# A change to a kernel

A Trainium2 kernel in raw Bass. Each change is traced through the code before it is run; then its result is given, and at the end why.

## The inputs

From the reference program:

~~~python
D_MODEL = 1024
BATCH = 1
SEQ = 256
DEPTH = 2
PLE_DIM = 256
D_MIX = D_MODEL
CONV_WIDTH = D_MIX // 4
CONV_GROUPS = 4
CONV_KERNEL = 31
SSD_WIDTH = D_MIX // 2
SSD_HEADDIM = 64
SSD_HEADS = SSD_WIDTH // SSD_HEADDIM
SSD_NGROUPS = 2
SSD_STATE = 128
SSD_CONV = 4
SSD_CHUNK = 128
MLA_HEADS = 4
MLA_NOPE_DIM = 64
MLA_ROPE_DIM = 32
MLA_V_DIM = D_MIX // 4 // MLA_HEADS
MLA_WIDTH = MLA_HEADS * MLA_V_DIM
MLA_Q_RANK = D_MODEL // 4
MLA_KV_RANK = D_MODEL // 8
ROPE_BASE = 10000.0
Q_BLOCK = 128
D_FF = 7 * D_MODEL // 2
N_EXPERTS = 8
TOP_K = 2
MOE_BLOCK = 128
N_DENSE = (DEPTH + 1) // 2
N_MOE = DEPTH // 2
CONV_IN = 2 * CONV_WIDTH
SSD_XBC = SSD_WIDTH + 2 * SSD_NGROUPS * SSD_STATE
IN_COLS = CONV_IN + SSD_WIDTH + SSD_XBC + SSD_HEADS + MLA_Q_RANK + MLA_KV_RANK + MLA_ROPE_DIM
RMS_EPS = 1e-6
LN_EPS = 1e-5
kernel_name = 'hybrid_conv_ssd_mla_moe_ple_trunk'
~~~

The reference program's inputs, by name, type and shape:

~~~text
x: float32 [1, 256, 1024]
p: float32 [2, 1, 256, 256]
positions: int32 [1, 256]
attn_norm_g: float32 [2, 1024]
w_in: float32 [2, 1024, 2472]
conv_dw_w: float32 [2, 31, 256]
conv_dw_b: float32 [2, 256]
conv_ln_g: float32 [2, 256]
conv_ln_b: float32 [2, 256]
ssd_conv_w: float32 [2, 4, 1024]
ssd_conv_b: float32 [2, 1024]
ssd_dt_bias: float32 [2, 8]
ssd_a_log: float32 [2, 8]
ssd_d: float32 [2, 8]
ssd_norm_g: float32 [2, 512]
mla_q_norm_g: float32 [2, 256]
mla_w_uq: float32 [2, 256, 384]
mla_kv_norm_g: float32 [2, 128]
mla_w_ukv: float32 [2, 128, 512]
w_out: float32 [2, 1024, 1024]
ffn_norm_g: float32 [2, 1024]
dense_w_gate: float32 [1, 1024, 3584]
dense_w_up: float32 [1, 1024, 3584]
dense_w_down: float32 [1, 3584, 1024]
moe_router: float32 [1, 1024, 8]
moe_w_gate: float32 [1, 8, 1024, 3584]
moe_w_up: float32 [1, 8, 1024, 3584]
moe_w_down: float32 [1, 8, 3584, 1024]
ple_norm_g: float32 [2, 1024]
ple_w_gate: float32 [2, 1024, 1024]
ple_w_proj: float32 [2, 256, 1024]
final_norm_g: float32 [1024]
~~~

## The kernel

This version passes the check below. Parts that the changes do not touch are left out, as marked.

~~~python
from contextlib import ExitStack
import numpy as np
import concourse.bass as bass
from concourse import mybir
F32 = mybir.dt.float32
F32R = mybir.dt.float32r
I32 = mybir.dt.int32
U32 = mybir.dt.uint32
ALU = mybir.AluOpType
ACT = mybir.ActivationFunctionType
AX = mybir.AxisListType
P = 128
D = 1024
KT = D // P
SEQ = 256
NT = SEQ // P
DEPTH = 2
# ... lines 18 to 25 left out
SCONV = 4
# ... lines 27 to 33 left out
QD = NOPE + ROPE
# ... lines 35 to 62 left out
HALF = CHUNK // 2
RUN = HALF // P
# ... lines 65 to 87 left out
    at, out = 0, {}
# ... lines 89 to 96 left out
CONST_AT, CONST_N = layout(CONST_PARTS)
LAYER_AT, LAYER_N = layout(LAYER_PARTS)
def trunk(nc, params, x, p, positions, w_in, w_uq, w_ukv, w_out, dense_g, dense_u, dense_d, router,
          moe_g, moe_u, moe_d, ple_g, ple_p, final_g, out):
    with ExitStack() as ctx:
        def sb(name, n, dt=F32):
            return ctx.enter_context(nc.sbuf_tensor(name, [P, n], dt))
        def sem(name):
            return ctx.enter_context(nc.semaphore(name))
        def shared(name, n, over, n_over):
            at = -(-nc.sbuf_base // 32) * 32
            buf = sb(name, n)
# ... lines 109 to 112 left out
        xs_b = sb("xs", NT * D)
# ... lines 114 to 116 left out
        par = sb("par", CONST_N + DEPTH * LAYER_N)
# ... lines 118 to 128 left out
        psum = ctx.enter_context(nc.psum_tensor("psum", [P, 8, 512], F32))
        h = h_b[:, :].rearrange("p (t d) -> p t d", t=NT)
        xs = xs_b[:, :].rearrange("p (t d) -> p t d", t=NT)
# ... lines 132 to 135 left out
        def lp(L, name, i=0, n=1):
            a = CONST_N + L * LAYER_N + LAYER_AT[name] + i
            return par[:, a:a + n]
        ident, tri, ones, group, iota = (const(n) for n in ("ident", "tri", "ones", "group", "iota"))
# ... lines 140 to 194 left out
        xg_hi = arena_b_r[:, 0:KT * P].rearrange("p (k s) -> p k s", k=KT)
        xg_lo = arena_b_r[:, KT * P:2 * KT * P].rearrange("p (k s) -> p k s", k=KT)
# ... lines 197 to 199 left out
        sg = gates_f[:, 0:D].rearrange("p (t c) -> p t c", t=2)
        hs = hs_f.rearrange("p (t c) -> p t c", t=2)
# ... lines 202 to 229 left out
        gfin = arena_a[:, 4 * SEQ:4 * SEQ + D]
# ... lines 231 to 243 left out
        rms = vt(2)
        rstd = vt(2)
# ... lines 246 to 271 left out
        loaded = [sem(f"loaded{s}") for s in range(SLOTS)]
        mloaded = [sem(f"mloaded{s}") for s in range(M_SLOTS)]
        ple_in = [sem(f"ple_in{c}") for c in range(4)]
        hi_ready, lo_ready, unit_used = sem("hi_ready"), sem("lo_ready"), sem("unit_used")
        x_hi_ready, y_hi_ready, conv_hi_ready, h_hi_ready, p_hi_ready = (sem(n) for n in (
            "x_hi_ready", "y_hi_ready", "conv_hi_ready", "h_hi_ready", "p_hi_ready"))
        moe_x_hi, heavy_h_hi = sem("moe_x_hi"), sem("heavy_h_hi")
        params_in, pos_in, wsmall_in = (sem(n) for n in ("params_in", "pos_in", "wsmall_in"))
# ... lines 280 to 285 stand in the diff
        h_ready, sumsq, ms_ready, rms_ready, xs_ready = (sem(n) for n in (
            "h_ready", "sumsq", "ms_ready", "rms_ready", "xs_ready"))
        conv_ready, csq_ready, chn_ready = (sem(n) for n in (
            "conv_ready", "csq_ready", "chn_ready"))
        (xtap_ready, xbc_ready, pads_ready) = (sem(n) for n in ("xtap_ready", "xbc_ready", "pads_ready"))
        (dtn_ready, dte_ready, dtu_ready, dtl_ready, nega_ready, adt_ready, acsd_ready, ea_ready,
         dec_ready, mix_ready, xdd_ready, ygz_ready, gss_ready, grm_ready, ytok_ready) = (
             sem(n) for n in ("dtn_ready", "dte_ready", "dtu_ready", "dtl_ready", "nega_ready", "adt_ready",
                              "acsd_ready", "ea_ready", "dec_ready", "mix_ready", "xdd_ready",
                              "ygz_ready", "gss_ready", "grm_ready", "ytok_ready"))
        (lss_ready, lrm_ready, qk_ready, score_ready, prob_ready, yT_ready) = (
            sem(n) for n in ("lss_ready", "lrm_ready", "qk_ready", "score_ready",
                             "prob_ready", "yT_ready"))
        (chosen_ready, dv_ready, ev_ready, flag_ready, sel_ready, selg_ready) = (sem(n) for n in (
            "chosen_ready", "dv_ready", "ev_ready", "flag_ready", "sel_ready", "selg_ready"))
        trig_arg, trig_ready = sem("trig_arg"), sem("trig_ready")
        dve_step, rstd_ready = sem("dve_step"), sem("rstd_ready")
        exact_ready = sem("exact_ready")
        class Banks:
            def __init__(self):
                self.full = [sem(f"full{b}") for b in range(8)]
                self.free = [sem(f"free{b}") for b in range(8)]
                self.count = [0] * 8
                self.uses = {}
            def fill(self, pe, name, b):
                if self.count[b]:
                    pe.wait_ge(self.free[b], self.count[b])
# ... lines 313 to 326 left out
        banks = Banks()
        g_full, g_free, u_full, u_free = (sem(n) for n in ("g_full", "g_free", "u_full", "u_free"))
        selgT_full, selgT_ready = sem("selgT_full"), sem("selgT_ready")
        lg_full, lg_free, lu_full, lu_free, lT_full, lT_ready = (sem(n) for n in (
            "lg_full", "lg_free", "lu_full", "lu_free", "lT_full", "lT_ready"))
        light_used, ld_full, lxg_full, lx_ready = (sem(n) for n in ("light_used", "ld_full", "lxg_full", "lx_ready"))
        yh_ready, yl_ready, lyh_ready, lyl_ready = (sem(n) for n in ("yh_ready", "yl_ready", "lyh_ready", "lyl_ready"))
        hT_full, hT_free, d_full, ysb_ready, sc_full, sc_free, xg_full, xg_free = (sem(n) for n in (
# ... lines 335 to 343 left out
        def after(k, s, n=1):
# ... lines 345 to 348 left out
        def body_of(i):
            return (START, 0) if isinstance(i, int) and i == 0 else (BODY, -LATER)
        def light_at(i, s):
            return (i, s - LATER) if s >= LATER else (i - 1, s - LATER + M_UNITS)
        def is_start(i, c):
            return isinstance(i, int) and i == 0 and c < LATER
        def ch_done(i, ch):
            return i * NCH + ch + 1
        def half_done(i, ch, half):
            return (i * NCH + ch) * 2 + half + 1
        def lT_done(i, n):
            return i * len(LIGHT_FILLS) + n + 1
        def hT_done(i, n):
            return i * HT_FILLS + n + 1
        def sc_done(i, n):
# ... lines 364 to 369 stand in the diff
        def d_done(i, half):
            return i * 2 + half + 1
        def turn_of(i, c):
# ... lines 373 to 448 left out
        def _(pe):
            mm, tr = nc.tensor.matmul, nc.tensor.transpose
# ... lines 451 to 467 left out
            def product(o, a, b, first, final):
                mm(o, a[0], b[0], start=first, stop=False)
                mm(o, a[0], b[1], start=False, stop=False)
                return mm(o, a[1], b[0], start=False, stop=final)
            def at(parts, *index):
                return tuple(x[index] for x in parts)
            ALLP = slice(None)
            xTp, pTp = (xT_hi, xT_lo), (pT_hi, pT_lo)
            def transpose_x(key, added=None, bank0=0, bs=range(4)):
                for b in bs:
                    o = banks.fill(pe, (key, b), bank0 + b)
                    for q in range(2):
                        for t in range(NT):
# ... lines 481 to 484 left out
                            if added:
                                last = tr(o[:, c:c + P], h[:, t, kt * P:kt * P + P], ident)
                            else:
                                last = mm(o[:, c:c + P], h[:, t, kt * P:kt * P + P], diag[:, t, :],
# ... lines 489 to 494 stand in the diff
                    pe.wait_ge(*xT_banks.pop(kt // 2))
            def channels_by_tokens(key, b):
                exact = EXACT[len(last_reader)]
                w = unit()
                o = banks.fill(pe, key, b)
                for m in range(2):
                    for kt in range(KT):
                        if exact:
                            if m == 0 and kt == 0:
                                pe.wait_ge(exact_ready, 2 * key[1] + 2)
                            last = mm(o[:, m * SEQ:m * SEQ + SEQ], w[:, kt, m * P:m * P + P], xT[kt],
                                      start=kt == 0, stop=kt == KT - 1)
                        else:
                            wait_xT(kt)
                            last = product(o[:, m * SEQ:m * SEQ + SEQ], at(w, ALLP, kt, slice(m * P, m * P + P)),
                                           at(xTp, ALLP, kt), kt == 0, kt == KT - 1)
# ... lines 511 to 539 left out
            def mixers(L):
# ... lines 541 to 567 left out
                for t in range(NT):
                    o = banks.fill(pe, ("kv", L, t), 4 + t)
                    mm(o, ckvT[:, t * P:t * P + P], wkv_b, start=True, stop=True).then_inc(
# ... lines 571 to 587 left out
                mm(o[:, 2 * SH:3 * SH], ones, adt[:, 0:SH], start=True, stop=True).then_inc(
# ... lines 589 to 672 left out
                mm(o, group, cacc.rearrange("p m s -> p (m s)"), start=True, stop=True).then_inc(
# ... lines 674 to 677 left out
                for t in range(NT):
                    for hd in range(MH):
                        c0 = (t * MH + hd) * VD
                        for b in range(t + 1):
                            last = mm(o[:, c0:c0 + VD], prT[t][:, hd, b, :], vs[:, b, hd, :], start=b == 0, stop=b == t)
                last.then_inc(banks.is_full(("pv", L)), 1)
                def gain_rows(half, b):
                    o = banks.fill(pe, ("gain", half), b)
                    for q in range(4):
                        last = mm(o[:, q * P:q * P + P], lp(L, "g_ffn", 4 * half + q).to_broadcast([P, P]), ident,
                                  start=True, stop=True)
                    last.then_inc(banks.is_full(("gain", half)), 1)
                if L == DEPTH - 1:
                    gain_rows(0, 3)
                def y_transposed(j, b):
                    key = ("yT", L, j)
                    o = banks.fill(pe, key, b)
                    for q in range(2):
                        m = 2 * j + q
# ... lines 697 to 702 stand in the diff
                o = banks.fill(pe, ("var", L), 5)
                mm(o, group, csq.rearrange("p m s -> p (m s)"), start=True, stop=True).then_inc(
                    banks.is_full(("var", L)), 1)
                if L == DEPTH - 1:
# ... lines 707 to 710 left out
                if L == DEPTH - 1:
# ... lines 712 to 714 left out
                for i, pair in enumerate(OUT_ORDER):
# ... lines 716 to 718 left out
                    elif i < 3:
# ... lines 720 to 796 left out
            for L in range(DEPTH):
                pe.wait_ge(xs_ready, 2 * (L + 1))
                transpose_x(("n", 3 * L))
                mixers(L)
# ... lines 801 to 806 stand in the diff
                    transpose_half(1, 1)
                    pe.wait_ge(*banks.taken(("pT", 1)))
                    pw = unit()
                    embedding(1, pw, 0, 0, 7)
                wait_xT(kt)
                for t in range(NT):
                    last = mm(lg[t][:, 0:NE], xr[kt][:, t * P:t * P + P], rt_v[:, kt, :], start=kt == 0, stop=kt == KT - 1)
# ... lines 814 to 819 left out
            mm(o[:, 0:3 * NE], tri_r[:, 0:P], counted[:, 0:3 * NE], start=True, stop=False)
            mm(o[:, 0:3 * NE], every, counted[:, 5 * NE:], start=False, stop=False)
            mm(o[:, 0:3 * NE], every, counted[:, 2 * NE:5 * NE], start=False, stop=True).then_inc(
# ... lines 823 to 826 left out
            for b in (6, 7):
                pe.wait_ge(banks.free[b], banks.count[b])
# ... lines 829 to 843 left out
            def scatter_heavy(n, b):
                t, half = divmod(n, 2)
                cols = slice(half * 512, half * 512 + 512)
                mm(psum[:, b, :], spread_of[0][:, t, :], heavy_y_hi[:, cols], start=True, stop=False)
                mm(psum[:, b, :], spread_of[0][:, t, :], heavy_y_lo[:, cols], start=False, stop=True).then_inc(sc_full, 1)
# ... lines 849 to 854 left out
            def spread(i, b=7):
# ... lines 856 to 860 left out
                for t in range(2 * NT):
                    last = tr(psum[:, b, t * P:t * P + P], selg[:, t, :], ident)
                last.then_inc(selgT_full, 1)
            def heavy_in(i, c):
# ... lines 865 to 867 left out
                    pe.wait_ge(lo_ready, turn_of(i, c) + 1)
                w = heavy_high(c), moe_low(ring_heavy(c, is_start(i, c)))
                if u == 0 and ch == 0 and kt % 2 == 0 and (kt % 4 == 0 or not is_start(i, c)):
# ... lines 871 to 880 stand in the diff
                            pe.wait_ge(ysb_ready, d_done(i - 1, b))
# ... lines 882 to 888 stand in the diff
                c = DOWN0 + j
                group, part = divmod(j, PARTS)
                pe.wait_ge(lo_ready, turn_of(i, c) + 1)
                w = heavy_high(c), moe_low(ring_heavy(c))
                for r, half, c0, n, a in pieces_of(part):
                    kt = RUN * group + r
                    ch, t = divmod(kt, 2 * RUN)
                    if j == 0 and c0 == 0 and r == 0:
                        pe.wait_ge(u_free, half_done(i, NCH - 1, half))
                    pe.wait_ge(hT_free, hT_done(i, HEAVY_FILLS.index((ch, t // 4 * 4, min(4, 2 * RUN - t // 4 * 4)))))
                    last = product(psum[:, half, c0:c0 + n], at((ehT_hi, ehT_lo), ALLP, kt), at(w, ALLP, slice(a, a + n)),
# ... lines 900 to 904 left out
            def light_in(i, c):
# ... lines 906 to 908 left out
                if c == 0:
                    pe.wait_ge(lx_ready, i + 1)
                if kt == 0 and u:
# ... lines 912 to 917 stand in the diff
                        a = half * HALF + b * 512
                        last = mm(psum[half * LIGHT:half * LIGHT + LIGHT, 4 + b, 0:n], xl[:, kt, :], w[:, a:a + n],
                                  start=kt == 0, stop=kt == KT - 1)
                last.then_inc((lg_full, lu_full)[u] if kt == KT - 1 else light_used, 1)
            def light_down(i, j, tail=False):
# ... lines 923 to 928 left out
                for r, half, c0, n, a in pieces_of(part):
                    kt = RUN * group + r
                    last = mm(psum[half * LIGHT:half * LIGHT + LIGHT, 2 if tail else 6, c0:c0 + n], elT(kt), w[:, a:a + n],
                              start=kt == 0, stop=kt == FKT - 1)
                last.then_inc(ld_full if j == M_DOWNS - 1 else light_used, 1)
            def heavy_hidden(i, r):
                ch, t0, n = HEAVY_FILLS[r]
                pe.wait_ge(u_free, half_done(i, ch, (t0 + n - 1) // RUN))
                later = not (isinstance(i, int) and i == 0)
                if r in (0, 4) and later:
                    pe.wait_ge(sc_free, sc_done(i - 1, {0: 3, 4: 7}[r]))
                elif r:
                    pe.wait_ge(hT_free, hT_done(i, r - 1))
                for q in range(n):
                    c = (t0 + q) * P
                    last = tr(psum[:, 7, q * P:q * P + P], sg_f[:, c:c + P], ident)
                last.then_inc(hT_full, 1)
            def light_hidden(i, f, b=6):
                ch, r, n = LIGHT_FILLS[f]
                pe.wait_ge(lu_free, ch_done(i, ch))
                for q in range(n):
                    last = tr(psum[:, b, q * P:q * P + P], light_s[:, (r + q) * P:(r + q + 1) * P], ident)
                last.then_inc(lT_full, 1)
            def beside(i, last=False):
                behind = not (isinstance(i, int) and i == 0)
                for k, s in body_of(i)[0]:
# ... lines 955 to 1000 left out
                    elif s == 41 and not last:
                        pe.wait_ge(sel_ready, i + 3)
                        pe.wait_ge(u_free, half_done(i, NCH - 1, 1))
# ... lines 1004 to 1031 left out
            for b in range(8):
                pe.wait_ge(banks.free[b], banks.count[b])
# ... lines 1034 to 1048 left out
            def last_x(half):
                transpose_x(("n", 3 * DEPTH - 1), lambda t, half: (sc_free, sc_done(n_iter - 1, 4 + 2 * half + t)), 4,
                            (2 * half, 2 * half + 1))
            pe.wait_ge(lyh_ready, n_iter)
            pe.wait_ge(sc_free, sc_done(n_iter - 1, 3))
            for t in range(NT):
                scatter_light(t, light_y_hi, LAST_SCATTER[2 * t:2 * t + 2], False)
            pe.wait_ge(lyl_ready, n_iter)
# ... lines 1057 to 1062 stand in the diff
                    w = after_unit(2 * half + i, HALF_K)
                    for t in range(NT):
                        o = banks.fill(pe, keys[t], bs[t]) if i == 0 else psum[:, bs[t], :]
                        for q in range(HALF_K):
                            kt = HALF_K * i + q
                            wait_xT(kt)
                            last = product(o, at(xTp, ALLP, kt, slice(t * P, t * P + P)), at(w, ALLP, q),
# ... lines 1070 to 1072 left out
                        elif half == 0 and t == 0:
# ... lines 1074 to 1110 left out
        def _(sp):
            def load(g, src, k, n):
                sp.dma_start(raw(g, k * n).rearrange("p (k n) -> p k n", k=k), src).then_inc(loaded[g % SLOTS], 16)
            for t in range(NT):
                sp.dma_start(h[:, t, :], x[0, t * P:t * P + P, :]).then_inc(x_in[t], 16)
            sp.dma_start(par[:, :], params).then_inc(params_in, 16)
            for g, u in enumerate(before_moe):
                if g >= SLOTS:
                    sp.wait_ge(*last_reader[g - SLOTS])
                load(g, *u)
            def moe_load(m, src):
                sp.dma_start(moe_raw(m).rearrange("p (k n) -> p k n", k=1), src).then_inc(mloaded[m % M_SLOTS], 16)
            sp.wait_ge(flag_ready, 1)
# ... lines 1124 to 1127 left out
            def beside(i, heavy, light_before, light):
                order_of, base = body_of(i)
                for n, (k, s) in enumerate(order_of):
                    if n < M_SLOTS and isinstance(i, int) and i == 0:
                        for s_old in range(n * CHUNK // UNIT, (n * CHUNK + CHUNK - 1) // UNIT + 1):
                            sp.wait_ge(*last_reader[N0 - 1 - (N0 - 1 - s_old) % SLOTS])
                    else:
                        sp.wait_ge(*reader_at(i, n - M_SLOTS))
# ... lines 1136 to 1142 left out
            sp.wait_ge(flag_ready, 2)
            before_last = sp.value_load(order[0:1, 0:1], min_val=PAIRS - 2, max_val=2 * PAIRS - 2)
            last_pair, n_iter = before_last + 1, before_last + 2
            with sp.Fori(PAIRS - 3, before_last) as before:
# ... lines 1147 to 1149 left out
            for j in range(M_DOWNS):
                sp.wait_ge(*tail_back(n_iter, j, M_SLOTS))
                moe_load(j - M_DOWNS, expert_unit(*last, DOWN0 + j))
            for c, (src, k, n) in enumerate(after_moe):
                covered = ((c + 1) * UNIT - 1) // CHUNK
                sp.wait_ge(*light_reader(n_iter - 1, M_UNITS - M_SLOTS + covered))
                sp.dma_start(after_raw(c).rearrange("p (k n) -> p k n", k=k), src).then_inc(ple_in[c], 16)
# ... lines 1157 to 1166 stand in the diff
        def _(pool):
            pool.dma_start(pos_i[:, :], positions).then_inc(pos_in, 16)
            for L in range(DEPTH):
# ... lines 1170 to 1181 left out
            pool.wait_ge(ygz_ready, DEPTH)
# ... lines 1183 to 1188 left out
            pool.wait_ge(*banks.taken((("n", 3 * DEPTH - 1), 0)))
            pool.dma_start(gfin, final_g.rearrange("(a n) -> a n", a=1).to_broadcast([P, D])).then_inc(gfin_in, 16)
        @block.scalar
        def _(act):
            A = nc.scalar.activation
            def split(g):
# ... lines 1195 to 1197 left out
                A(high(g, sizes[g]), raw(g, sizes[g]), ACT.Copy).then_inc(hi_ready, 1)
            def moe_split(i, c, m):
                act.wait_ge(*moe_landed(m, i))
                act.wait_ge(*high_reader(i, c))
                A(heavy_high(c), moe_raw(m), ACT.Copy).then_inc(hi_ready, 1)
# ... lines 1203 to 1208 left out
            def square(k, i, quarters):
                t, half, there = quarters[i]
                act.wait_ge(*there)
                if i == 3:
                    act.wait_ge(sumsq, 4 * k + 1)
                A((router_squares if k == 3 * DEPTH - 2 else squares)[i % 3], h[:, t, half * 512:half * 512 + 512], ACT.Square,
                  accum_out=ss[:, 2 * t + half:2 * t + half + 1]).then_inc(sumsq, 1)
            def norm(k, quarters, squared=0):
                if k:
                    warm_up()
                for i in range(squared, 4):
                    square(k, i, quarters)
                roots(k, quarters)
            def roots(k, quarters):
# ... lines 1223 to 1226 left out
                for t in range(NT):
                    half = [b for a, b, _ in quarters if a == t][1]
                    A(rms[:, t:t + 1], ss[:, 2 * t + half:2 * t + half + 1], ACT.Sqrt, scale=1.0 / D,
                      bias=ms[:, t:t + 1]).then_inc(rms_ready, 1)
# ... lines 1231 to 1237 left out
            def take_pT(L):
                o = banks.filled(act, ("pT", L))
                A(pT_hi[L], o.rearrange("p (k s) -> p k s", k=2), ACT.Copy).then_inc(p_hi_ready, 1)
            def park(half, t):
                o = banks.filled(act, ("pp", 1, half, t))
                a = (2 * half + t) * 512
                A(parking[:, a:a + 512], o, ACT.Copy).then_inc(banks.is_free(("pp", 1, half, t)), 1)
            def mixers(L):
# ... lines 1246 to 1263 left out
                A(lrm[:, 2:4], lss[:, 2:4], ACT.Sqrt, scale=1.0 / KVRANK, bias=eps_rms).then_inc(lrm_ready, 1)
                def take_xbc(j):
                    o = banks.filled(act, ("xbc", L, j))
                    for q in range(2):
                        m = 2 * j + q
                        A(xbcT[:, m, :], o[:, q * SEQ:q * SEQ + SEQ], ACT.Copy,
                          scale=lp(L, "sw", m * SCONV + SCONV - 1))
                    A(xpad[:, 2 * j:2 * j + 2, SCONV - 1:], o.rearrange("p (m s) -> p m s", m=2), ACT.Copy).then_inc(
# ... lines 1272 to 1282 left out
                A(ckvT, o[:, 0:SEQ], ACT.Copy, scale=lp(L, "kvg")).then_inc(banks.is_free(("ckvT", L)), 1)
# ... lines 1284 to 1292 left out
                for t in range(NT):
                    o = banks.filled(act, ("q", L, t))
                    A(qf[:, t, :, :], o[:, 0:MH * QD].rearrange("p (h d) -> p h d", h=MH), ACT.Copy).then_inc(
                        banks.is_free(("q", L, t)), 1)
                for t in range(NT):
                    o = banks.filled(act, ("kv", L, t)).rearrange("p (h d) -> p h d", h=MH)
                    A(kf[:, t, :, 0:NOPE], o[:, :, 0:NOPE], ACT.Copy)
                    A(vs[:, t, :, :], o[:, :, NOPE:], ACT.Copy).then_inc(banks.is_free(("kv", L, t)), 1)
# ... lines 1301 to 1305 left out
                for name, buf in (("qT", qT), ("kT", kT)):
                    for t in range(NT):
                        o = banks.filled(act, (name, L, t))
                        A(buf[0:QD, :, t * P:t * P + P], o[0:QD, :].rearrange("p (h s) -> p h s", h=MH),
                          ACT.Copy).then_inc(banks.is_free((name, L, t)), 1)
                o = banks.filled(act, ("btok", L))
                A(btok.rearrange("p g n -> p (g n)"), o[:, 0:SG * SN], ACT.Copy).then_inc(
# ... lines 1313 to 1331 left out
                for j in range(3):
                    o = banks.filled(act, ("prT", L, j))
                    A(prT_f[:, j * 512:(j + 1) * 512], o, ACT.Copy).then_inc(banks.is_free(("prT", L, j)), 1)
                o = banks.filled(act, ("st", L))
                A(st, o, ACT.Copy).then_inc(banks.is_free(("st", L)), 1)
# ... lines 1337 to 1344 left out
                A(grm, gss, ACT.Sqrt, scale=SG / SSDW, bias=eps_rms).then_inc(grm_ready, 1)
# ... lines 1346 to 1348 left out
                def take_yT(j):
                    o = banks.filled(act, ("yT", L, j))
                    for q in range(2):
                        m = 2 * j + q
                        last = A(yT_hi[:, m, :], o[:, q * SEQ:q * SEQ + SEQ], ACT.Copy,
                                 scale=lp(L, "sng", m) if j < 2 else 1.0)
# ... lines 1355 to 1363 left out
                for m in range(2):
                    last = A(csq[:, m, :], cacc[:, m, :], ACT.Silu, scale=lp(L, "lng", m), bias=lp(L, "lnb", m))
                last.then_inc(conv_hi_ready, 1)
                act.wait_ge(conv_hi_ready, 2 * L + 1)
                A(yT_hi[:, 6:8, :], csq, ACT.Copy).then_inc(conv_hi_ready, 1)
                if L == DEPTH - 1:
                    for half in range(2):
                        o = banks.filled(act, ("gain", half))
                        A(gain_of[half], o, ACT.Copy).then_inc(banks.is_free(("gain", half)), 1)
# ... lines 1373 to 1377 left out
            for L in range(DEPTH):
                f = NF + L * FRONT1
                if L == 0:
                    norm(0, [(t, half, (x_in[t], 16)) for t, half in quarters])
# ... lines 1382 to 1388 stand in the diff
                    split(L * FRONT1 + g)
                mixers(L)
                warm_up()
                o_added = [(t, half, banks.taken(("o", L, t, half))) for half in range(2) for t in range(NT)]
                for half in range(2):
                    for i in range(2):
                        square(3 * L + 1, 2 * half + i, o_added)
                    if L == 0:
                        take_xT(3 * L + 1, L, "g_ffn", (2 * half, 2 * half + 1))
                    else:
                        o = banks.filled(act, (("n", 3 * L + 1), 2 * half))
                        for q in range(2):
                            last = A(xr[4 * half + q], o[:, q * SEQ:q * SEQ + SEQ], ACT.Copy, scale=lp(L, "g_ffn", 4 * half + q))
# ... lines 1402 to 1407 left out
                if L == 0:
                    act.wait_ge(rstd_ready, 1)
                    h_done = [(t, half, banks.taken(("d", t, half))) for t, half in quarters]
                    for c in range(EXPERT_UNITS):
                        cb = c // 4
                        if c < 4 * NCB and c % 4 == 1:
                            for t in range(NT):
# ... lines 1415 to 1417 left out
                                A(dsg[:, t, :], o, ACT.Silu, scale=rstd[:, t:t + 1]).then_inc(banks.is_free(("g", cb, t)), 1)
                        if c < EXPERT_UNITS - 1:
                            split(f + c + LEAD)
                        if (4 < c < 4 * NCB and c % 4 == 1) or c == 4 * NCB:
                            for t in range(NT):
                                o = banks.filled(act, ("hT", cb - 1, t))
                                A(hT_hi[:, 4 * cb - 4:4 * cb, t * P:t * P + P],
                                  o.rearrange("p (k s) -> p k s", k=4), ACT.Copy).then_inc(h_hi_ready, 1)
                else:
# ... lines 1427 to 1437 left out
                    def first_heavy(half):
                        act.wait_ge(xg_full, half + 1)
                        A(xg_hi[:, 4 * half:4 * half + 4, :],
                          psum[:, (6, 7)[half], :].rearrange("p (k s) -> p k s", k=4), ACT.Copy).then_inc(moe_x_hi, 1)
                    def first_light():
                        act.wait_ge(lxg_full, 1)
                        A(xl_f, psum[:, 5, :], ACT.Copy).then_inc(lx_ready, 1)
                    def take_rows(i, part):
# ... lines 1446 to 1448 left out
                        A(xl_next.rearrange("p (k s) -> p k s", k=KT)[:, kts, :], o[:, :, P:], ACT.Copy).then_inc(
                            moe_x_hi, 1)
                    def next_light(i):
                        act.wait_ge(moe_x_hi, xg_done(i, 3))
                        act.wait_ge(lu_full, ch_done(i - 1, NCH - 1))
                        A(xl_f, xl_next, ACT.Copy).then_inc(lx_ready, 1)
# ... lines 1455 to 1458 left out
                    def silu(i, ch):
                        act.wait_ge(g_full, ch_done(i, ch))
                        if ch:
                            act.wait_ge(u_free, half_done(i, ch - 1, 1))
                        flat = psum[:, 0:4, :].rearrange("p b c -> p (b c)")
                        for half in range(2):
                            cols = slice(half * HALF, half * HALF + HALF)
                            A(in_runs(sg_f[:, cols]), by_run(flat[:, cols]), ACT.Silu).then_inc(g_free, 1)
# ... lines 1467 to 1472 left out
                    def light_hi(i, f, b=6):
# ... lines 1474 to 1476 left out
                        A(elT_f[:, a:a + n * P], psum[:, b, 0:n * P], ACT.Copy).then_inc(lT_ready, 1)
                    def take_spread(i, b=7):
                        act.wait_ge(selgT_full, i + 1)
                        A(spread_r, psum[:, b, :], ACT.Copy).then_inc(selgT_ready, 1)
                    def heavy_hi(i, r):
# ... lines 1482 to 1484 left out
                        A(ehT_hi[:, kt:kt + n, :], psum[:, 7, 0:n * P].rearrange("p (k s) -> p k s", k=n),
                          ACT.Copy).then_inc(heavy_h_hi, 1)
                    def take_heavy_y(i):
                        for half in range(2):
                            act.wait_ge(d_full, d_done(i, half))
                            A(heavy_y[:, half * 512:half * 512 + 512], psum[:, half, :], ACT.Copy).then_inc(
                                ysb_ready, 1)
                    def heavy_y_parts(i):
                        act.wait_ge(ysb_ready, d_done(i, 1))
                        A(heavy_y_hi, heavy_y, ACT.Copy).then_inc(yh_ready, 1)
                    def take_light_y(i, b=6):
                        act.wait_ge(ld_full, i + 1)
                        A(light_y_hi, psum[:, b, :], ACT.Copy).then_inc(lyh_ready, 1)
# ... lines 1498 to 1500 left out
                    A(heavy_high(0)[:, 0:D], moe_raw(0)[:, 0:D], ACT.Copy).then_inc(first_hi, 1)
                    A(heavy_high(0)[:, D:], moe_raw(0)[:, D:], ACT.Copy).then_inc(hi_ready, 1)
# ... lines 1503 to 1552 left out
                    def after_split(n, c):
                        act.wait_ge(ple_in[c], 16)
                        act.wait_ge(*high_reader(n, c))
                        A(high(N0 + c), after_raw(c), ACT.Copy).then_inc(hi_ready, 1)
# ... lines 1557 to 1572 left out
                for i in range(4):
                    square(3 * L + 2, i, h_done)
                roots(3 * L + 2, h_done)
                act.wait_ge(rstd_ready, 2 * L + 2)
                h_added = [(t, half, (h_ready, 4 * L + 2 * half + t + 1)) for half in range(2) for t in range(NT)]
                def first_half_squares():
                    for i in range(2):
# ... lines 1580 to 1587 stand in the diff
                f = NF + EXPERT_UNITS
                if L == 0:
                    split(f + 3)
# ... lines 1591 to 1595 left out
                else:
                    after_split(n_iter, 3)
                    gates(0)
# ... lines 1599 to 1604 stand in the diff
            steps = [0]
            def step(ins):
                steps[0] += 1
                ins.then_inc(dve_step, 1)
                dve.wait_ge(dve_step, steps[0])
            def means_of(k, by_half=False):
                for t in range(NT):
                    i = t if by_half else 2 * t
                    dve.wait_ge(sumsq, 4 * k + i + 1)
                    V.tensor_scalar(ms[:, t:t + 1], ss[:, 2 * t:2 * t + 1], 1.0 / D, RMS_EPS, ALU.mult,
                                    ALU.add).then_inc(ms_ready, 1)
            def rstd_of(k):
                dve.wait_ge(rms_ready, NT * (k + 1))
                if k % 3:
                    V.reciprocal(rstd, rms).then_inc(rstd_ready, 1)
                    dve.wait_ge(rstd_ready, k - k // 3)
                else:
                    step(V.reciprocal(rstd, rms))
            def diagonals():
                for t in range(NT):
                    V.tensor_scalar(diag[:, t, :], ident, rstd[:, t:t + 1], None, ALU.mult).then_inc(xs_ready, 1)
# ... lines 1626 to 1688 left out
            def mixers(L):
# ... lines 1690 to 1800 left out
                scale = float(QD) ** -0.5
# ... lines 1802 to 1908 left out
            def embed(L, n_iter):
# ... lines 1910 to 1915 left out
                for half in range(2):
                    buf = sg if half == 0 else hs
                    for t in range(NT):
                        dve.wait_ge(*banks.taken(("pg", L, half, t)))
                        if L:
                            a = (2 * half + t) * 512
                            step(V.tensor_tensor(buf[:, t, :], fetched[:, a:a + 512], buf[:, t, :], ALU.mult))
                        else:
                            o = banks.filled(dve, ("pp", L, half, t))
# ... lines 1925 to 1932 stand in the diff
                dve.wait_ge(p_hi_ready, L + 1)
                o = banks.filled(dve, ("pT", L))
                rest(pT_lo[L], o.rearrange("p (k s) -> p k s", k=2), pT_hi[L]).then_inc(banks.is_free(("pT", L)), 1)
            def experts():
# ... lines 1937 to 1942 left out
                blocks = [slice(t * 8, t * 8 + 8) for t in range(NT)]
# ... lines 1944 to 1946 left out
                for t, c in enumerate(blocks):
# ... lines 1948 to 2026 left out
                def light_y_rest(i, b=6):
                    dve.wait_ge(lyh_ready, i + 1)
                    rest(light_y_lo, psum[:, b, :], light_y_hi).then_inc(lyl_ready, 1)
                def first_heavy(half):
                    dve.wait_ge(moe_x_hi, half + 1)
                    kts = slice(4 * half, 4 * half + 4)
                    rest(xg_lo[:, kts, :], psum[:, (6, 7)[half], :].rearrange("p (k s) -> p k s", k=4),
                         xg_hi[:, kts, :]).then_inc(xg_free, 1)
                def take_rows(i, part):
                    dve.wait_ge(moe_x_hi, xg_done(i, part))
                    kts = slice(2 * part, 2 * part + 2)
                    rest(xg_lo[:, kts, :], rows_of(XG_BANKS[part])[:, :, 0:P], xg_hi[:, kts, :]).then_inc(xg_free, 1)
                def by_run(v):
                    return v.rearrange("p (c r) -> p r c", r=RUN)
                def in_runs(v):
# ... lines 2042 to 2048 stand in the diff
                        v = in_runs(sg_f[:, cols])
                        V.tensor_tensor(v, by_run(flat[:, cols]), v, ALU.mult).then_inc(u_free, 1)
                def light_gated(i, ch):
# ... lines 2052 to 2054 left out
                    V.tensor_tensor(v, by_run(psum[:, 4:6, :].rearrange("p b c -> p (b c)")[:, 0:HALF]), v,
                                    ALU.mult).then_inc(lu_free, 1)
                def heavy_rest(i, r):
                    dve.wait_ge(heavy_h_hi, hT_done(i, r))
                    ch, t, n = HEAVY_FILLS[r]
                    kt = ch * 2 * RUN + t
                    rest(ehT_lo[:, kt:kt + n, :], psum[:, 7, 0:n * P].rearrange("p (k s) -> p k s", k=n),
# ... lines 2062 to 2166 left out
            for L in range(DEPTH):
# ... lines 2168 to 2218 left out
                        after_split(n_iter, 1 + half)
                means_of(3 * L + 2, by_half=L > 0)
                rstd_of(3 * L + 2)
# ... lines 2222 to 2233 stand in the diff
    mask = np.zeros((P, 2 * P))
    mask[:, P:] = np.where(i[:, None] >= i[None, :], 0.0, NEG)
    inv = np.float32(10000.0) ** (-np.arange(0, ROPE, 2, dtype=np.float32) / np.float32(ROPE))
# ... lines 2237 to 2249 left out
    for L in range(DEPTH):
# ... lines 2251 to 2272 left out
~~~

## The check

Each version is built for the chip and then run in the instruction-level simulator with its race detector on. The run must end, and the outputs must be finite and agree with the reference within bounds. A version can fail by a data race, a semaphore race, a deadlock, NaN or inf, wrong values, a read of memory that it has not written, or a refusal by the build. The simulator fills memory that was never written with NaN and refuses most reads of bytes that still belong to an earlier tile.

## Change 1, to the kernel above

~~~diff
--- before.py
+++ after.py
@@ -280,6 +280,7 @@
         x_in = [sem(f"x_in{t}") for t in range(NT)]
         ptok_in, last_ptok_in, gfin_in, out_ready, out_done = (sem(n) for n in (
             "ptok_in", "last_ptok_in", "gfin_in", "out_ready", "out_done"))
+        out_scaled, last_rstd, gained = sem("out_scaled"), sem("last_rstd"), sem("gained")
         table_in, eps_ready = sem("table_in"), sem("eps_ready")
         parked_out, fetched_in = sem("parked_out"), sem("fetched_in")
         first_hi, first_lo = sem("first_hi"), sem("first_lo")
@@ -364,6 +365,8 @@
             return i * 8 + n + 1
         def xg_done(i, part):
             return part // 2 + 1 if isinstance(i, int) and i == 0 else i * 4 + part - 1
+        def up_bank(i, ch):
+            return 4 if isinstance(i, int) and i == 0 and ch == 0 else 0
         XG_BANKS = (2, 3, 7, 6)
         def rows_of(b):
             return psum[:, b, 0:2 * ROWS].rearrange("p (k s) -> p k s", k=2)
@@ -489,6 +492,10 @@
                                           start=True, stop=True)
                     last.then_inc(banks.is_full((key, b)), 1)
                     xT_banks[b] = banks.taken((key, b))
+            def keep_running(n, b):
+                pe.wait_ge(banks.free[b], banks.count[b])
+                for _ in range(n):
+                    mm(psum[:, b, :], ident, par[:, 0:512], start=True, stop=True)
             xT_banks = {}
             def wait_xT(kt):
                 if kt // 2 in xT_banks:
@@ -697,6 +704,8 @@
                         for t in range(NT):
                             last = tr(o[:, q * SEQ + t * P:q * SEQ + t * P + P], ytok[:, t, m * P:m * P + P], ident)
                     last.then_inc(banks.is_full(key), 1)
+                if L == 0:
+                    keep_running(1, 3)
                 pe.wait_ge(*banks.taken(("pv", L)))
                 y_transposed(2, 0)
                 pe.wait_ge(csq_ready, L + 1)
@@ -801,6 +810,7 @@
                 if L == 0:
                     dense()
                     ple(0)
+                    keep_running(4, 4)
             lg = [banks.fill(pe, ("lg", t), t) for t in range(NT)]
             for kt in range(KT):
                 if kt == HALF_K:
@@ -871,10 +881,16 @@
                     pe.wait_ge(xg_free, xg_done(i, kt // 2))
                 if c == 0 and not in_halves:
                     pe.wait_ge(xg_free, xg_done(i, 1))
+                b0 = up_bank(i, ch) if u else 0
+                if b0 and kt == 0:
+                    pe.wait_ge(lx_ready, 1)
                 for b in range(4):
                     if kt == 0 and b < 2:
                         if u:
-                            pe.wait_ge(g_free, half_done(i, ch, b))
+                            if not b0:
+                                pe.wait_ge(g_free, half_done(i, ch, b))
+                        elif ch and up_bank(i, ch - 1):
+                            pe.wait_ge(g_free, half_done(i, ch - 1, b))
                         elif ch:
                             pe.wait_ge(u_free, half_done(i, ch - 1, b))
                         elif not in_halves:
@@ -882,7 +898,7 @@
                     if in_halves and b % 2 == 0:
                         pe.wait_ge(*((first_lo, 1), (lo_ready, S0 + 1))[b // 2])
                     cols = slice(b * 512, min(b * 512 + 512, CHUNK))
-                    last = product(psum[:, b, 0:cols.stop - cols.start], at((xg_hi, xg_lo), ALLP, kt), at(w, ALLP, cols),
+                    last = product(psum[:, b0 + b, 0:cols.stop - cols.start], at((xg_hi, xg_lo), ALLP, kt), at(w, ALLP, cols),
                                    kt == 0, kt == KT - 1)
                 last.then_inc((g_full, u_full)[u] if kt == KT - 1 else unit_used, 1)
             def heavy_down(i, j):
@@ -912,6 +928,8 @@
                     pe.wait_ge(lg_free, ch_done(i, ch))
                 elif kt == 0 and ch:
                     pe.wait_ge(lu_free, ch_done(i, ch - 1))
+                elif kt == 0 and up_bank(i, 0):
+                    pe.wait_ge(u_free, half_done(i, 0, 1))
                 w = moe_raw(m)
                 for b, n in ((0, 512), (1, HALF - 512)):
                     for half in range(2):
@@ -1057,6 +1075,7 @@
             for t in range(NT):
                 scatter_light(t, light_y_lo, LAST_SCATTER[2 * t:2 * t + 2], True)
             last_x(0)
+            keep_running(3, 3)
             for half in range(2):
                 keys, bs = [("pg", 1, half, t) for t in range(NT)], ((4, 5), (6, 7))[half]
                 for i in range(2):
@@ -1157,10 +1176,10 @@
             sp.wait_ge(ysb_ready, d_done(n_iter - 1, 1))
             sp.wait_ge(parked_out, 16)
             sp.dma_start(fetched, parked).then_inc(fetched_in, 16)
-            for t in range(NT):
-                for half in range(2):
-                    sp.wait_ge(out_ready, 2 * t + half + 1)
-                    c = slice(half * 512, half * 512 + 512)
+            for half in range(2):
+                c = slice(half * 512, half * 512 + 512)
+                for t, there in enumerate((out_ready, out_scaled)):
+                    sp.wait_ge(there, half + 1)
                     sp.dma_start(out[0, t * P:t * P + P, c], xs[:, t, c]).then_inc(out_done, 16)
             sp.wait_ge(out_done, 16 * 2 * NT)
         @block.gpsimd
@@ -1382,7 +1401,7 @@
                     act.wait_ge(params_in, 16)
                     split(0)
                 else:
-                    norm(3 * L, h_added, squared=2)
+                    norm(3 * L, h_added, squared=3)
                     split(FRONT1 + 1)
                 take_xT(3 * L, L, "g_attn")
                 for g in range(1 + L, 4):
@@ -1580,8 +1599,8 @@
                         square(3 * L + 3, i, h_added)
                 def gates(half):
                     for t in range(NT):
-                        if L == DEPTH - 1 and half and t:
-                            square(3 * DEPTH, 2, h_added)
+                        if half and t:
+                            square(3 * L + 3, 2, h_added)
                         o = banks.filled(act, ("pg", L, half, t))
                         buf = sg if half == 0 else hs
                         A(buf[:, t, :], o, ACT.Sigmoid, scale=rstd[:, t:t + 1]).then_inc(banks.is_free(("pg", L, half, t)), 1)
@@ -1599,6 +1618,10 @@
                     first_half_squares()
                     gates(1)
             norm(3 * DEPTH, h_added, squared=3)
+            act.wait_ge(last_rstd, 1)
+            act.wait_ge(gained, 4)
+            for half, buf in enumerate((sg, hs)):
+                A(xs[:, 1, half * 512:half * 512 + 512], buf[:, 1, :], ACT.Copy, scale=rstd[:, 1:2]).then_inc(out_scaled, 1)
         @block.vector
         def _(dve):
             V = nc.vector
@@ -1925,8 +1948,14 @@
                             V.tensor_tensor(buf[:, t, :], o, buf[:, t, :], ALU.mult).then_inc(
                                 banks.is_free(("pp", L, half, t)), 1)
                             dve.wait_ge(*banks.taken(("pp", L, half, t)))
-                        v = h[:, t, half * 512:half * 512 + 512]
+                        cols = slice(half * 512, half * 512 + 512)
+                        v = h[:, t, cols]
                         V.tensor_tensor(v, v, buf[:, t, :], ALU.add).then_inc(h_ready, 1)
+                        if L:
+                            if half == t == 0:
+                                dve.wait_ge(gfin_in, 16)
+                            dve.wait_ge(h_ready, 4 * L + 2 * half + t + 1)
+                            V.tensor_tensor(buf[:, t, :], v, gfin[:, cols], ALU.mult).then_inc(gained, 1)
                     if L == 0 and half == 0:
                         split(f + 4)
             def take_pT(L):
@@ -2042,7 +2071,7 @@
                     return v.rearrange("p (r c) -> p r c", r=RUN)
                 def gated(i, ch):
                     dve.wait_ge(u_full, ch_done(i, ch))
-                    flat = psum[:, 0:4, :].rearrange("p b c -> p (b c)")
+                    flat = psum[:, up_bank(i, ch):up_bank(i, ch) + 4, :].rearrange("p b c -> p (b c)")
                     for half in range(2):
                         dve.wait_ge(g_free, half_done(i, ch, half))
                         cols = slice(half * HALF, half * HALF + HALF)
@@ -2222,12 +2251,13 @@
                 embed(L, n_iter)
             k = 3 * DEPTH
             means_of(k, by_half=True)
-            rstd_of(k)
-            dve.wait_ge(gfin_in, 16)
-            for t in range(NT):
-                for c in (slice(0, 512), slice(512, D)):
-                    V.scalar_tensor_tensor(out=xs[:, t, c], in0=h[:, t, c], scalar=rstd[:, t:t + 1], in1=gfin[:, c],
-                                           op0=ALU.mult, op1=ALU.mult).then_inc(out_ready, 1)
+            dve.wait_ge(rms_ready, NT * (k + 1))
+            V.reciprocal(rstd, rms).then_inc(last_rstd, 1)
+            dve.wait_ge(last_rstd, 1)
+            dve.wait_ge(gained, 4)
+            for half, buf in enumerate((sg, hs)):
+                V.tensor_scalar(xs[:, 0, half * 512:half * 512 + 512], buf[:, 0, :], rstd[:, 0:1], None,
+                                ALU.mult).then_inc(out_ready, 1)
 def _constants():
     i = np.arange(P)
     group = (i[:, None] // 64 == i[None, :] // 64) / np.float32(64)
~~~

### Trace

1. The hunks in order.
- Three semaphores are added: `out_scaled`, `last_rstd`, `gained`.
- `up_bank(i, ch)` is 4 for the Python integer `i == 0` with `ch == 0`, else 0.
- `keep_running(n, b)` waits `banks.free[b]` and runs n matmuls of `ident` by `par[:, 0:512]` into bank b. It is called as (1,3) in the mixers of layer 0, (4,4) after `ple(0)`, and (3,3) after `last_x(0)`.
- `heavy_in` puts the first up product in banks 4 to 7, with changed waits. `light_in` gains a `u_free` wait.
- SP stores the output half by half on two semaphores.
- ACT makes square 2 of layer 0 earlier (`squared=3`) and writes `xs[:, 1]` at the end.
- DVE multiplies `v` by `gfin` into `buf` in `embed`, `gated` reads from `up_bank`, and the output tail is rewritten.

2. Do the `keep_running` operands exist? `ident` is used by earlier transposes, and `par` arrives in one DMA. `CONST_PARTS` includes `ident, tri, ones, group`. The output is 512 fp32, one bank, which is legal. Each matmul is `start=True`, and the next tracked tenant also starts afresh, behind it on the PE queue, where the Trainium skill says matmuls start and complete in program order. The tracker count is not raised, so no later wait changes.

3. Can the tracked waits hang? For (1,3), the previous tenant of bank 3 must be evacuated. In layer 1 `gain_rows(0, 3)` waits the same way a few lines earlier, and the next line waits for `("pv", L)` anyway. For (4,4), all of `ple(0)` is already issued on PE, so its consumers can finish. Neither wait depends on a later PE instruction that is visible.

4. Call (3,3) runs after the MoE, which uses banks outside the tracker. Bank 3 last held gate and up columns, whose evacuation precedes the down products through `u_free`. All four heavy scatters are taken by `pe.wait_ge(sc_free, sc_done(n_iter - 1, 3))`. The light scatters sit in `LAST_SCATTER`, whose value is left out. `last_x(0)` waits for evacuations 4 and 5 (half 0) and then fills banks 4 and 5; half 1 waits for 6 and 7 and fills 6 and 7. That pairing would suit a layout in 4 to 7, but does not prove it. If bank 3 were among them, the warm-up would overwrite a pending half 1. This stays open.

5. Up product, i = 0, ch = 0. `flat` is at most four banks. With D_FF = 3584 and two chunks (fills 0 and 4 start the chunks in `heavy_hidden`), CHUNK = 1792, HALF = 896, RUN = 7. Gate units are c = 0..7, up units c = 8..15. Up writes `psum[:, b0 + b, ...]`, banks 4..7, from c = 8.

6. Who holds 4..7 then? Banks 6 and 7 held the gathered rows for `first_heavy`; the gate waited `xg_free` for `xg_done(0, 0)` = 1 at kt 0 and `xg_done(0, 2)` = 2 at kt 4, so both are read. Bank 5 held `lxg`, read by `first_light`; `pe.wait_ge(lx_ready, 1)` closes it. Bank 4's earlier tenant is not printed.

7. The gate of chunk 1 goes to banks 0..3 again. It now waits `g_free` for `half_done(0, 0, b)`, 1 and 2, both at kt 0. Only `silu` reads chunk 0's gate there, and it increments `g_free` after each half. Up of chunk 1 has `b0 = 0` and waits `g_free` 3 and 4. `gated(0, 0)` reads banks 4..7 and `gated(0, 1)` 0..3, matching. `sg_f` reuse is still held by `silu`'s `u_free` wait. For a loop variable `up_bank` returns 0 and everything is as before.

8. The removed `u_free` wait at unit 16 had protected more. Half 1 of up is flat columns 896..1791, banks 5, 6 and 7. `heavy_hidden(0, 0)` has t0 = 0, n = 4, so it waits only `half_done(0, 0, 3 // 7 = 0)` = 1, then transposes into bank 7. Could that meet DVE reading half 1 in bank 7?

9. Light unit 0 now waits `u_free` for `half_done(i, 0, 1)` = 2. So where does it stand? The down side needs 28 * 1024 / 1792 = 16 units; SP's tail loads exactly `M_DOWNS` light units, so `LATER` appears to equal 16 and M_UNITS to be 48. Light unit 0 then goes with slot s = 16, after up has been issued, so its wait cannot starve up. Fill 0 must come after slot 15 and before the chunk 1 gate finishes at slot 23. If its hook is at slot 17 or later, light unit 0's wait precedes it and bank 7 is free. The hook lines are left out. Fill 1 waits half 1 itself (7 // 7 = 1).

10. Light writes banks 4 and 5 after that same wait, so DVE's reads there are over. `lu_free` and `lg_free` are untouched.

11. Square 2 in layer 0, k = 3: `h_added[2]` needs `h_ready` 3, from DVE's half 1, t = 0. DVE needs `pg` half 1, t 0, whose sigmoid ACT issued one trip earlier. DVE also runs `split(f + 4)` after half 0; that unit appears to feed half 1's gates, so ACT must have split it before `gates(1)`. No cycle shows. `squared=3` then leaves only i = 3, so k = 3 still increments `sumsq` four times. The address of `squares[2]` is not printed.

12. `embed(1)`: DVE adds into `v`, increments `h_ready` to 5..8, waits for that value, then overwrites `buf[:, t, :]` with `v * gfin`. The wait covers both the read-after-write on `h` and the reuse of `buf`. `gfin_in` is waited before the first use; the Pool DMA waits only on the x evacuation, long past. ACT's squares read `h`, not `buf`, and `gained` reaches 4.

13. Tail: DVE waits `rms_ready` for both roots, writes `rstd`, and waits `last_rstd`. ACT's older `rstd` reads in `gates` precede its roots. ACT waits `last_rstd` and `gained` 4 before reading `sg[:, 1]`, `hs[:, 1]` and `rstd[:, 1:2]`; DVE waits the same for t = 0. The value is h * gain * rstd, as before. `xs` halves are disjoint. A copy with a per-partition scale is already used for `ckvT`.

14. SP waits `out_ready` 1, `out_scaled` 1, then 2 and 2; each producer increments twice in half order. Four DMAs give 64 on `out_done`, equal to 16 * 2 * NT.

15. Weighing: nothing printed breaks. The riskiest access is the first up product in banks 4 to 7, closed by `pe.wait_ge(u_free, half_done(i, 0, 1))` in `light_in`, provided fill 0 stands behind it. A race in bank 7, or in bank 3 at the tail, remains the likeliest failure; the forecast is a pass.

Verdict before the run: it passes the check (chance of passing: 74 in 100).

### Result

The version failed with a data race.

~~~text
PsumBankConflict: PSUM bank conflict (core 0): PE WRITE(psum) and the earlier DVE READ(psum) both use PSUM bank 7, partitions 0-31, and nothing orders them: the earlier instruction is DVE instruction #647 and engine PE is only synchronized with DVE instructions through #646.
Prior Instruction I-13219 : DVE TensorTensor wait:S[g_free]>=2 out=[dt.float32@arena_b_set+2944:[[7760, 128], [1, 896]]] in=[dt.float32@psum_set+2944:[[4096, 128], [1, 7], [7, 128]], dt.float32@arena_b_set+2944:[[7760, 128], [1, 896]]] op=AluOpType.mult  update:S[u_free]++1
Current Instruction I-3123 :  PE Matmult wait:S[u_free]>=1 out=[dt.float32@psum_set+3584:[[4096, 128], [1, 128]]] in=[dt.float32@par_set:[[1238, 128], [1, 128]], dt.float32@arena_b_set+2048:[[7760, 128], [1, 128]]] start_tensor_calc=True stop_tensor_calc=True is_transpose=True tile_size=(128, 128) tile_position=(0, 0) 
~~~

## Trying a fix

Step 8 found it: `heavy_hidden(0, 0)` waits `u_free` 1, while DVE #647, which raises it to 2, reads from psum 2944 into bank 7; PE's transpose starts at 3584. Step 9's light wait comes too late. The fill itself must wait for half 1 when `up_bank` is 4.

~~~diff
--- before.py
+++ after.py
@@ -952,5 +952,5 @@
             def heavy_hidden(i, r):
                 ch, t0, n = HEAVY_FILLS[r]
-                pe.wait_ge(u_free, half_done(i, ch, (t0 + n - 1) // RUN))
+                pe.wait_ge(u_free, half_done(i, ch, 1 if up_bank(i, ch) else (t0 + n - 1) // RUN))
                 later = not (isinstance(i, int) and i == 0)
                 if r in (0, 4) and later:
~~~

Fill 0 of the first pair now waits `u_free` 2, so both DVE reads of banks 4 to 7 end before bank 7 is written. DVE needs only `u_full` 1 and `g_free` 2 for that, both from work already issued, so no cycle should arise. Other fills keep their counts. The remaining risk is a fault further on, chiefly `keep_running(3, 3)` in bank 3 against the left-out `LAST_SCATTER`. A pass is likely. Chance of passing: 87 in 100.

The patched version passed the check.

The run confirms the cure in the simulator; the patched version was not run on a chip. The wait now covers the DVE read that still held the bank. "The fill itself must wait" is too strong: any `u_free` >= 2 wait ahead of it on the PE queue would do. `HEAVY_FILLS` is left out, but the `HEAVY_FILLS.index` line in `heavy_down` looks up fills that start at 0, 4, 8 and 12 when `RUN` is 7, as the message's runs of 7 show. In chunk 0 the last three already waited for half 1, so they keep their counts.

## Why change 1 failed

The deciding rule is in the message and in the Trainium skill's PSUM page alike: two engines on one bank and quadrant must be ordered. Before the change the up product lay in banks 0 to 3, so `gated` never read the bank of the fills, and a wait for the half of `sg_f` being transposed sufficed. On a chip an overlap would raise `PSUM_COLLISION` and can return wrong reads; the transposes can also overwrite up columns not yet read.

The trace in hindsight. Step 9 let step 8's question go with "If its hook is at slot 17 or later, light unit 0's wait precedes it and bank 7 is free", and step 15 treated `light_in`'s `u_free` wait as the closing line. No printed line puts fill 0 behind light unit 0, and the run shows that it was not. The fill's own wait, `(t0 + n - 1) // RUN`, follows columns of `sg_f` and not the bank that gained a reader; that was visible in print. "Nothing printed breaks" in step 15 was therefore false, and so was its forecast of a pass.

The second doubt, step 4's bank 3, is present unchanged in the patched version, and the check found no fault there.

To carry over. When a product moves to other PSUM banks, go through every existing access to those banks and check that it is ordered against the product's new writes and reads on other engines. Its own wait, a wait ahead of it on the same queue or a chain of waits can do that. Where the position of such a wait rests on left-out lines, the case stays open.
